# A change to a kernel

A Trainium2 kernel in raw Bass. Each change is traced through the code before it is run; then its result is given, and at the end why.

## The inputs

From the reference program:

~~~python
D_MODEL = 1024
BATCH = 1
SEQ = 256
DEPTH = 2
N_CONV_LAYERS = DEPTH // 2
N_ATTN_LAYERS = DEPTH - N_CONV_LAYERS
N_HEADS = 8
HEAD_DIM = D_MODEL // (2 * N_HEADS)
V_HEAD_DIM = 2 * HEAD_DIM
CONV_WIDTH = 31
FFN_CONV_WIDTH = 3
D_FF = ((8 * D_MODEL // 3 + 255) // 256) * 256
N_BUCKETS = 32
MAX_DISTANCE = 128
MAX_EXACT = N_BUCKETS // 2
Q_BLOCK = 128
EPS = 1e-6
N_MIXERS = 2
CHUNK = 64
RMS_EPS = 1e-6
RWKV_HEAD = 64
RWKV_HEADS = D_MODEL // RWKV_HEAD
DECAY_LORA = max(32, int(round(1.8 * D_MODEL ** 0.5 / 32)) * 32)
A_LORA = max(32, int(round(1.8 * D_MODEL ** 0.5 / 32)) * 32)
GATE_LORA = max(32, int(round(0.6 * D_MODEL ** 0.8 / 32)) * 32)
GN_EPS = 64e-5
N_SHIFT_MIX = 6
SGU_BLOCK = 128
D_SGU = D_MODEL
SGU_GROUPS = 8
SGU_GROUP_DIM = D_SGU // SGU_GROUPS
LN_EPS = 1e-5
D_FF_2 = -(-8 * D_MODEL // (3 * 256)) * 256
N_A = (DEPTH + 1) // N_MIXERS + (0 if N_MIXERS == 2 else 0)
N_B = DEPTH // N_MIXERS
_drawn_inputs = setup_inputs
def setup_inputs(seed=0):
    out = dict(first_inputs(seed))
    for name, value in second_inputs(seed + 1).items():
        if name != "x":
            out[name + "_2"] = value
    return out
def setup_inputs(seed=0):
    import zlib
    import numpy as np
    out = dict(_drawn_inputs(seed))
    spreads = {}
    factors = {'cm_b1': 2.966, 'rwkv_gn_b_2': 3.584, 'sgu_b_in_2': 4.847, 'sgu_ln_b_2': 8.0}
    for name, (base, spread) in spreads.items():
        noise = np.random.default_rng([zlib.crc32(name.encode()), seed]).standard_normal(out[name].shape)
        drawn = base * np.exp(spread * noise) if base else spread * noise
        out[name] = __import__('jax').numpy.asarray(drawn.astype(out[name].dtype))
    for name, factor in factors.items():
        out[name] = (out[name] * factor).astype(out[name].dtype)
    return out
~~~

## The kernel

This version passes the check below. Parts that the changes do not touch are left out, as marked.

~~~python
from contextlib import ExitStack
import math
import numpy as np
import concourse.bass as bass
from concourse import mybir
F32 = mybir.dt.float32
F32R = mybir.dt.float32r
ALU = mybir.AluOpType
ACT = mybir.ActivationFunctionType
AX_X = mybir.AxisListType.X
ds = bass.ds
P = 128
D = 1024
T = 256
DC = D // P
DFF = 2816
FC = DFF // P
# ... lines 18 to 36 left out
PHASES = [
    ("conv_up", 16, KT), ("conv_down", 8, KT), ("ffn0_up", 2 * FC, KT), ("ffn0_down", 16, KT_DOWN),
    ("att_v", 8, KT), ("att_k", 8, KT), ("att_q", 8, KT), ("att_out", 8, KT),
    ("ffn1_up", 2 * FC, KT), ("ffn1_down", 16, KT_DOWN),
    ("rw_r", 8, KT), ("rw_k", 8, KT), ("rw_v", 8, KT), ("rw_out", 8, KT),
    ("glu0_up", 2 * FC, KT), ("glu0_down", 16, KT_DOWN),
    ("sgu_v", 8, KT), ("sgu_u", 8, KT), ("sgu_out", 8, KT),
    ("glu1_up", 2 * FC, KT), ("glu1_down", 16, KT_DOWN),
]
NAMES = [n for n, _, _ in PHASES]
START, COUNT, TILES, OWN = {}, {}, {}, {}
# ... lines 48 to 59 left out
for _n, _per, _slots in (("conv_up", 4, 4), ("conv_down", 6, 3), ("ffn0_up", 1, 1), ("ffn0_down", 8, 4),
# ... lines 61 to 66 left out
def riders(name, i, r):
# ... lines 68 to 72 left out
    return [x for x in found if not isinstance(i, int) or x[0] < MODS]
SLOT_USERS = [m % SLOTS for m in range(MOD_START)]
for _n in RIDES:
    for _i in range(COUNT[_n] // SLOTS):
        SLOT_USERS += [s for r in range(SLOTS) for _, s, _ in riders(_n, _i, r)]
# ... lines 78 to 92 left out
CONSTS = [("ident", P), ("ones", P), ("eps", 3), ("heads", P), ("before", P), ("upto", P)] + [(f"level{n}", P) for n in range(7)] \
# ... lines 94 to 99 left out
NCONST = _at
EARLY = CCOL["heads"]
def constants():
# ... lines 103 to 107 left out
    put("ones", np.ones((P, P)))
# ... lines 109 to 119 left out
    put("whole_row", (np.arange(15)[None, :] == 7) * np.ones((P, 1)))
    put("future", np.repeat((np.arange(384)[None, :] < 127) * -1e30, 8, axis=0))
    return out
def program(nc, w8, w11, wmod, par, con, xin, relb, crow, lora_in, lora_out, sgu_ws, sgu_bs, out):
    scratch = nc.dram_tensor("rel_bias_rows", (HEADS, 384), F32, kind="Internal").ap()
    with ExitStack() as ctx:
        used = {}
        def S(name):
            if name not in used:
                used[name] = ctx.enter_context(nc.semaphore(name))
            return used[name]
        base = nc.sbuf_base + (-nc.sbuf_base) % 32
        top = [base]
# ... lines 133 to 145 left out
        con_sb = fixed("con_sb", [P, NCONST])
# ... lines 147 to 165 left out
        OH = at(2, "OH", [P, DC, T], F32R)
        OL = at(3, "OL", [P, DC, T], F32R)
        tmp = at(4, "tmp", [P, 4, 2, T])
        GH = at(5, "GH", [P, FC, T], F32R)
        GL = at(5, "GL", [P, FC, T], F32R, plus=4 * FC * T)
# ... lines 171 to 232 left out
        PS = [ctx.enter_context(nc.psum_tensor(f"ps{n}", [P, 512], F32)) for n in range(8)]
# ... lines 234 to 238 left out
        def const(name, width=P):
            return con_sb[:, CCOL[name]:CCOL[name] + width]
        eps, ln_eps, gn_eps = (con_sb[:, CCOL["eps"] + n:CCOL["eps"] + n + 1] for n in range(3))
        ident, ones, heads_ones = const("ident"), const("ones"), const("heads")
# ... lines 243 to 246 left out
        mod_done = S("mod_done")
# ... lines 248 to 250 left out
        for name in ("conv_up", "conv_down", "ffn0_up", "att_v", "att_q", "att_out", "ffn1_up", "rw_r", "rw_k",
                     "rw_v", "rw_out", "glu0_up", "sgu_v", "sgu_out", "glu1_up"):
# ... lines 253 to 255 left out
        UP = ["ffn0_up", "ffn1_up", "glu0_up", "glu1_up"]
        for k, name in enumerate(("ffn0_down", "ffn1_down", "glu0_down", "glu1_down")):
# ... lines 258 to 273 left out
        def wait(eng, sem, value):
            if isinstance(value, int) and value <= 0:
                return
            eng.wait_ge(sem, value)
        def bodies(eng, name, body, peel_first=False, peel_last=False):
            n = COUNT[name] // SLOTS
            a, b = int(peel_first), n - int(peel_last)
# ... lines 281 to 310 left out
        def _(sp):
            sp.dma_start(cond[:], crow.to_broadcast([P, D])).then_inc(S("c_landed"), 16)
            def load_mod(m, s, slots):
                wait(sp, mod_done, slot_free(m, s) if isinstance(m, int) else m - (slots - 1))
                sp.dma_start(modraw[:, s], wmod[ds(m, 1)].rearrange("a p n -> p (a n)")).then_inc(mod_landed[s], 16)
            def load_unit(name, i, r):
                kt = TILES[name]
                src = w8 if kt == KT else w11
                wait(sp, lo_made, START[name] - 3 + r + 4 * i)
                sp.dma_start(raw[:, r, 0:kt * P], src[ds(OWN[name] + 4 * i + r, 1)].rearrange("a p n -> p (a n)")
                             ).then_inc(raw_landed[r], 16)
            def load_riders(name, i, r):
                for m, s, _ in riders(name, i, r):
                    load_mod(m, s, RIDES[name][2])
            def distance_biases():
# ... lines 326 to 328 left out
                sp.wait_ge(mod_done, 96)
                skewed = bass.AP(tensor=scratch.tensor, offset=0, ap=[[1, P], [384, HEADS], [1, T]])
                sp.dma_start(biasrev[:], skewed).then_inc(S("bias_landed"), 16)
            def lora_weights():
                sp.wait_ge(evac_done, START["rw_r"])
# ... lines 334 to 340 left out
            after_four = {"att_q": distance_biases, "rw_r": lora_weights,
                          "sgu_v": gating_weights}
            sp.dma_start(X[:], xin.rearrange("p (c t) -> p c t", c=DC)).then_inc(x_landed, 16)
            for m in range(MOD_START):
                load_mod(m, m % SLOTS, SLOTS)
                if m == 0:
                    sp.dma_start(con_sb[:, 0:EARLY], con[:, 0:EARLY]).then_inc(con_landed, 16)
                if m == 1:
                    sp.dma_start(par_sb[:], par).then_inc(par_landed, 16)
            for r in range(LEAD):
                load_unit("conv_up", 0, r)
            def body(name, i):
                for r in range(SLOTS):
                    if r >= LEAD or name != "conv_up" or not isinstance(i, int):
                        load_unit(name, i, r)
                    if r == SLOTS - 1:
                        rides = name, i, 0
                    elif isinstance(i, int) and i == 0:
                        before = NAMES[max(NAMES.index(name) - 1, 0)]
                        rides = before, COUNT[before] // SLOTS - 1, r + 1
                    else:
                        rides = name, i - 1, r + 1
                    if rides[0] != name or r == SLOTS - 1 or not isinstance(i, int) or i:
                        load_riders(*rides)
            for name in NAMES:
                if name == "conv_down":
                    sp.dma_start(con_sb[:, EARLY:NCONST], con[:, EARLY:NCONST]).then_inc(S("rest_landed"), 16)
                    sp.dma_start(small[0:32, 16:24], relb).then_inc(S("rest_landed"), 16)
                if name in after_four:
                    body(name, 0)
                    after_four[name]()
                    body(name, 1)
                else:
                    bodies(sp, name, lambda i, last: body(name, i), peel_first=True)
            for c in range(DC):
                wait_x(sp, 7, c)
                sp.dma_start(out[:, c * T:(c + 1) * T], X[:, c]).then_inc(S("stored"), 16)
# ... lines 378 to 383 stand in the diff
                wait(pe, S("cv_ready"), c - 1)
                for j in range(PE_TAPS):
                    ins = pe.matmul(PS[5 + 2 * q][:, 0:T], diags[:, q, j],
                                    upad[:].rearrange("p c t -> p (c t)")[:, ds((PAD + T) * c + j, T)],
                                    start=(j == 0), stop=(j == PE_TAPS - 1))
                ins.then_inc(S("taps_done"), 1)
# ... lines 390 to 396 stand in the diff
                    for r in range(SLOTS):
                        u = start + 4 * i + r
                        k0 = kt * (r % 2) if down else 0
                        bank = PS[r - r % 2 if down else r]
                        pe.wait_ge(lo_made, u + 1)
                        if not (fresh and isinstance(i, int) and i == 0):
                            wait(pe, evac_done, u - 3)
                        elif r == 0:
                            pe.wait_ge(evac_done, start)
                        for k in range(kt):
                            if r == 0 or (down and r == 1):
                                pe.wait_ge(S("hidden_split") if down else operand_ready, ready_at[name] + k0 + k + 1)
                            w = slice(k * P, (k + 1) * P)
                            first = k == 0 and (not down or r % 2 == 0)
                            final = k == kt - 1 and (not down or r % 2 == 1)
# ... lines 412 to 423 stand in the diff
            def norm(n):
                sum_chunks(S("xsq_ready"), DC * n, SQ, T, S("xstat_done"))
            def first_layer(name, n):
                def between(i, r):
                    if isinstance(i, int) and i == 0 and r == 1:
                        pe.wait_ge(S("sq_added"), squares_added(n, True) + DC - 2)
                        pe.matmul(STAT[:, T:2 * T], ones, Y[:, 0], start=True, stop=False)
# ... lines 431 to 462 stand in the diff
                for g in range(count):
                    wait(pe, copied, g - len(banks) + 1)
                    for q in range(4):
                        ins = pe.transpose(PS[banks[g % len(banks)]][:, q * P:(q + 1) * P], src(g, q), ident)
                    ins.then_inc(done, 1)
            pe.wait_ge(evac_done, START["att_k"])
            transposes(4, lambda g, q: V[:, 4 * (g % 2) + q, (g // 2) * P:(g // 2 + 1) * P], (4, 5, 6, 7),
                       S("vt_copied"), S("vt_done"))
            layer("att_q", PH, PL)
            pe.wait_ge(evac_done, START["att_out"])
            pe.wait_ge(S("vt_copied"), 4)
            pe.matmul(PS[5][:, 0:2], ones, small[:, 2:4], start=True, stop=True).then_inc(S("lam_sum"), 1)
            NA = 2 * HEADS
            def scores(n):
                h, qb = n // 2, n % 2
                nk = P * (qb + 1)
                wait(pe, S("att_scaled"), n - 1)
                for c in range(2):
                    rows = slice(HEAD_DIM * c, HEAD_DIM * (c + 1))
                    ins = pe.matmul(PS[2 * (n % 2) + c][:, 0:nk], Q[rows, h, qb * P:(qb + 1) * P], K[rows, h, 0:nk],
                                    start=True, stop=True)
                ins.then_inc(S("att_scores"), 1)
            scores(0)
            for n in range(NA + 2):
                if n + 1 < NA:
                    scores(n + 1)
                if 1 <= n <= NA:
                    m = n - 1
                    pe.wait_ge(S("att_probs"), m + 1)
                    if m == 1:
                        pe.wait_ge(S("lam_ready"), 1)
                    wait(pe, S("aT_copied"), m - 1)
                    for kb in range(m % 2 + 1):
                        ins = pe.transpose(PS[4 + m % 2][:, kb * P:(kb + 1) * P], aa[:, m % 2, kb * P:(kb + 1) * P], ident)
                    ins.then_inc(S("aT_done"), 1)
                if n >= 2:
                    m = n - 2
                    pe.wait_ge(S("aT_copied"), m + 1)
                    wait(pe, S("o_copied"), m - 1)
                    for kb in range(m % 2 + 1):
                        ins = pe.matmul(PS[6 + m % 2][:, 0:P], VT[:, kb, (m // 2) * P:(m // 2 + 1) * P],
                                        aT[:, m % 2, kb * P:(kb + 1) * P], start=(kb == 0), stop=(kb == m % 2))
                    ins.then_inc(S("pv_done"), 1)
            for c in range(HEADS):
                pe.wait_ge(S("osq_ready"), c + 1)
# ... lines 508 to 524 stand in the diff
                                                       (2 * LORA + P, P, 3, 0)]):
                src = min(j, 2)
                for k in range(DC):
                    pe.wait_ge(S("xs_ready"), 3 * k + src + 1)
                    ins = pe.matmul(PS[bank][p0:p0 + width, 0:T], l1[:, k, c0:c0 + width], xs[src][:, k],
# ... lines 530 to 536 stand in the diff
                if b == 0:
                    ins = pe.matmul(bank[:, 0:T], l2[0:LORA, 0, c * P:(c + 1) * P], root[0:LORA, 0], start=True, stop=True)
                elif b == 1:
                    ins = pe.matmul(bank[:, 0:T], l2[LORA:P, 0, c * P:(c + 1) * P], root[LORA:P, 0], start=True, stop=True)
                else:
                    pe.matmul(bank[:, 0:T], l2[:, 1, c * P:(c + 1) * P], root[:, 1], start=True, stop=False)
                    ins = pe.matmul(bank[:, 0:T], l2[:, 2, c * P:(c + 1) * P], inv[:, 0], start=False, stop=True)
                ins.then_inc(S("lora2_done"), 1)
            layer("rw_k", RH2, RL2)
            pe_groups = [slice(2 * g, 2 * g + 2) for g in range(4)]
            def half_sums(dst, src, c):
                w = CCOL["half_row"] + 14 - 2 * c
                return pe.matmul(dst, con_sb[:, w:w + RH], src, start=(c == 0), stop=(c == DC - 1))
            def spread_halves(dst, head_rows, rows, c):
                return pe.matmul(dst, head_rows[:, c * P:(c + 1) * P], rows, start=True, stop=True)
            def kk_squares(i, r):
                k = 4 * i + r
                if 1 <= k < 5:
                    pe.wait_ge(S("lora2_used"), 3 * DC)
                    pe.wait_ge(S("kksq_ready"), k)
                    for c in (2 * k - 2, 2 * k - 1):
                        ins = half_sums(PS[4][0:RH, 0:T], BON[:, c], c)
                    if k == 4:
                        ins.then_inc(S("kkstat_done"), 1)
                if 6 <= k:
                    pe.wait_ge(S("kkinv_ready"), 1)
                    pe.wait_ge(S("head_rows_made"), 1)
                    for c in range(4 * (k - 6), 4 * (k - 6) + 4):
                        wait(pe, S("kk_ready"), c - 2)
                        spread_halves(PS[5 + c % 3][:, 0:T], head_rows_k, inv[0:RH, 0], c).then_inc(S("kk_spread"), 1)
            layer("rw_v", OH, OL, kk_squares, peel_first=True)
            pe.wait_ge(evac_done, START["rw_out"])
            def rw_src(g, q):
                if g < 4:
                    return V_[:, 4 * (g % 2) + q, (g // 2) * P:(g // 2 + 1) * P]
                return (Bt_ if g < 6 else Kt_)[:, 4 * (g % 2) + q, 0:P]
            def turn(g):
                wait(pe, S("rwt_copied"), g - 3)
                for q in range(4):
                    ins = pe.transpose(PS[g % 4][:, q * P:(q + 1) * P], rw_src(g, q), ident)
# ... lines 577 to 582 stand in the diff
                pe.matmul(PS[4 + g][:, :], heads_ones, BON[:, pe_groups[g]].rearrange("p c t -> p (c t)"),
                          start=True, stop=True).then_inc(S("bpsum_done"), 1)
            pe.wait_ge(S("rw_tilde"), 1)
            for g in range(4, 8):
                turn(g)
            pe.wait_ge(S("rwt_copied"), 8)
            def start_inverse(tb):
                for b in range(4):
                    n = 4 * tb + b
                    rows = slice(RN * (b % 2), RN * (b % 2 + 1))
                    if b < 2:
                        wait(pe, S("x_copied"), 24 * tb)
                    wait(pe, S("at_made"), n - 1)
                    for q in range(4):
                        c = 4 * (b // 2) + q
                        ins = pe.matmul(PS[b % 2][:, q * P:(q + 1) * P], Bt_[rows, c, tb * P:(tb + 1) * P],
                                        AR[rows, c, tb, 0], start=True, stop=True)
# ... lines 600 to 609 stand in the diff
            def x_part(tb, step):
                n, b = 24 * tb + step, step % 4
                pe.wait_ge(S("ml_made"), n + 1)
                if step < 4:
                    pe.wait_ge(S("t0_copied"), 4 * tb + b + 1)
                else:
                    pe.wait_ge(S("t_added"), n - 3)
                wait(pe, S("x_copied"), n - 1)
                for q in range(4):
                    ins = pe.matmul(PS[b % 2][:, q * P:(q + 1) * P], ML[:, b % 2, q], Tm[:, b, q], start=True, stop=True)
                ins.then_inc(S("x_done"), 1)
            def tx_part(tb, step):
                n, b, w = 24 * tb + step, step % 4, 2 << (step // 4)
                pe.wait_ge(S("x_copied"), n + 1)
                wait(pe, S("t_added"), n - 1)
                if step < 4:
                    pe.wait_ge(S("t0_copied"), 4 * tb + 4)
                for q in range(4):
                    x, tt = Xs[:, b % 2, q], TT[tb][:, b, q]
                    dst = [PS[2 + b % 2][:, 256 * h + q * RN:256 * h + (q + 1) * RN].rearrange("p (m w) -> p m w", w=w)
                           for h in range(2)]
                    if step < 20:
                        pe.matmul(dst[0], tt, x.rearrange("p (m two w) -> p m two w", two=2, w=w)[:, :, 0],
                                  start=True, stop=True)
                    ins = pe.matmul(dst[1], x, tt.rearrange("p (m two w) -> p m two w", two=2, w=w)[:, :, 1],
                                    start=True, stop=True)
                ins.then_inc(S("tx_done"), 1)
            def inverse_step(tb, step):
                x_part(tb, step)
                if step:
                    tx_part(tb, step - 1)
            def head(b, q):
                return 8 * (b // 2) + b % 2 + 2 * q
            def rows_of(b):
# ... lines 644 to 681 left out
                for q in range(4):
                    v = VR[:, tb, head(b, q) * RN:(head(b, q) + 1) * RN]
                    dst = PS[p][rows, q * P:(q + 1) * P]
                    pe.matmul(dst, Us[:, b % 2, q * RN:(q + 1) * RN], apb[:, b % 2, q], start=True, stop=False)
                    ins = pe.matmul(dst, v, apk[:, b % 2, q, P:2 * P], start=False, stop=(tb == 0))
                    if tb:
                        ins = pe.matmul(dst, SZ[:, head(b, q)], AR[:, 4 * (b // 2) + q, 1, 1], start=False, stop=True)
                ins.then_inc(S("yc_done"), 1)
                if tb == 0:
                    for q in range(4):
                        hd = slice(head(b, q) * RN, (head(b, q) + 1) * RN)
                        dst = PS[p + 1][rows, q * RN:(q + 1) * RN]
                        pe.matmul(dst, Btok[:, 0, hd], Us[:, b % 2, q * RN:(q + 1) * RN], start=True, stop=False)
                        ins = pe.matmul(dst, Btok[:, 1, hd], VR[:, 0, hd], start=False, stop=True)
                    ins.then_inc(S("state_done"), 1)
            part = {"gram": gram, "z": z_part, "u": u_part, "y": y_part}
            start_inverse(0)
            for step in range(24):
                inverse_step(0, step)
            tx_part(0, 23)
            start_inverse(1)
            pe.wait_ge(S("bon_ready"), 4)
            for step in range(24):
                inverse_step(1, step)
                if step % 6 in BESIDE:
                    part[BESIDE[step % 6]](0, step // 6)
            tx_part(1, 23)
            for what, b in SECOND_BLOCK:
                part[what](1, b)
            pe.wait_ge(S("yc_copied"), 8)
            for g in range(4):
                pe.matmul(PS[g][:, :], heads_ones, Yc[:, 2 * g:2 * g + 2].rearrange("p c t -> p (c t)"),
                          start=True, stop=True).then_inc(S("gnsum_done"), 1)
            for c in range(DC):
# ... lines 716 to 729 stand in the diff
            def gate_sums(i, r):
                if 4 * i + r == 0:
                    pe.wait_ge(evac_done, START["sgu_u"])
                    for c in range(DC):
                        ins = pe.matmul(STAT[:, 0:T], ones, Vs_[:, c], start=(c == 0), stop=(c == DC - 1))
                    ins.then_inc(S("sv_sum"), 1)
                if 4 * i + r == 3:
                    pe.wait_ge(S("ws_copied"), 2)
                    for c in range(DC):
                        pe.wait_ge(S("svsq_ready"), c + 1)
# ... lines 740 to 748 stand in the diff
                wait(pe, S("sgu_used"), g - 1)
# ... lines 750 to 758 stand in the diff
                u = START[name] + 4 * i + r + LEAD
                s = (r + LEAD) % SLOTS
                act.wait_ge(raw_landed[s], 16 * (START[name] // 4 + (r + LEAD) // SLOTS + 1) + 16 * i)
                wait(act, mm_done, u - 3)
                act.activation(hi[:, s, 0:kt * P], raw[:, s, 0:kt * P], ACT.Copy).then_inc(hi_made, 1)
            def layer(name, evacuate, peel_first=False):
                start, kt, nxt = START[name], TILES[name], next_tiles(name)
                def body(i, last):
                    for r in range(SLOTS):
                        if not (last and r >= LEAD):
                            weights_hi(name, i, r, kt)
                        elif nxt:
                            weights_hi(name, i, r, nxt)
                        evacuate(i, r, start + 4 * i + r)
                bodies(act, name, body, peel_first=peel_first or start == 0, peel_last=(nxt != kt or start == 0))
            def copy_out(dst, func=ACT.Copy, b=None):
                def evacuate(i, r, u):
                    act.wait_ge(mm_done, u + 1)
                    c = 4 * i + r
                    o = dst[:].rearrange("p c t -> p (c t)")[:, ds(T * c, T)]
                    if b is None:
                        ins = act.activation(o, PS[r][:, 0:T], func)
                    else:
                        ins = act.activation(o, PS[r][:, 0:T], func, bias=par_sb[:, ds(COL[b[0]] + b[1] + c, 1)])
                    ins.then_inc(evac_done, 1)
                return evacuate
            flatY, flatSQ = (x[:].rearrange("p c t -> p (c t)") for x in (Y, SQ))
            def with_square(down, biased=False):
                act.preload_act_table(ACT.Sqrt)
                def evacuate(i, r, u):
                    if down and r % 2 == 0:
                        return
                    act.wait_ge(mm_done, u + 1)
# ... lines 792 to 804 left out
            def scaled_hi(n, gain):
                for c in range(DC):
                    wait_x(act, n - 1, c)
                    act.activation(OH[:, c], X[:, c], ACT.Copy, scale=gain(c)).then_inc(S("oh_ready"), 1)
# ... lines 809 to 819 left out
            def norm(n, shifts=()):
                if n:
                    x_root(n)
                for dst, shift, base in shifts:
                    for c in range(DC):
                        act.wait_ge(S("ht_ready"), base + c + 1)
# ... lines 826 to 832 left out
            def conv_ffn_up(name, l):
# ... lines 834 to 846 left out
                layer(name, evacuate, peel_first=(l == 0))
            def glu_up(name, n):
                def evacuate(i, r, u):
                    q = r // 2
                    pair = pair0[name] + 2 * i + q
                    if r % 2:
                        if isinstance(i, int) and i == 0 and r == 1:
# ... lines 854 to 857 left out
                layer(name, evacuate, peel_first=True)
# ... lines 859 to 873 left out
            norm(0, [(OH, 0, 0)])
            def conv_up(i, r, u):
                if r % 2:
# ... lines 877 to 881 left out
                    if not (isinstance(i, int) and c == DC - 1):
# ... lines 883 to 889 left out
            for c in range(DC):
# ... lines 891 to 893 left out
                act.activation(OH[:, c], Y[:, c], ACT.Copy).then_inc(S("oh_ready"), 1)
            layer("conv_down", with_square(False, True))
            residual(0)
            norm(1, [(OH, 24, DC)])
            conv_ffn_up("ffn0_up", 0)
            layer("ffn0_down", with_square(True))
# ... lines 900 to 904 left out
            layer("att_v", values_root, peel_first=True)
# ... lines 906 to 911 left out
            layer("att_k", queries_hi, peel_first=True)
# ... lines 913 to 933 left out
                if n >= 2:
                    m = n - 2
                    act.wait_ge(S("pv_done"), m + 1)
                    act.activation(O[:, m // 2, (m % 2) * P:(m % 2 + 1) * P], PS[6 + m % 2][:, 0:P], ACT.Copy
                                   ).then_inc(S("o_copied"), 1)
                    if m % 2:
                        act.wait_ge(S("o_copied"), m + 1)
                        act.activation(SQ[:, m // 2], O[:, m // 2], ACT.Square).then_inc(S("osq_ready"), 1)
            take_root(root[0:HEADS, 0], PS[0][0:HEADS, 0:T], 1 / P, eps[0:HEADS], S("ostat_done"), 1, S("oroot_ready"))
            for c in range(DC):
                act.wait_ge(S("o_normed"), c + 1)
                act.activation(OH[:, c], O[:, c], ACT.Copy).then_inc(S("oh_ready"), 1)
            layer("att_out", with_square(False))
            residual(2)
            norm(3, [(OH, 48 + 24, 3 * DC)])
            conv_ffn_up("ffn1_up", 1)
            layer("ffn1_down", with_square(True))
            residual(3)
            norm(4)
            def mixed_hi(n, dst):
                for c in range(DC):
                    act.wait_ge(S("xt_ready"), DC * n + c + 1)
                    act.activation(dst[:, c], xt[:, c % 4], ACT.Copy).then_inc(S("xh_ready"), 1)
            mixed_hi(0, OH)
            layer("rw_r", copy_out(R_))
            mixed_hi(1, RH2)
            mixed_hi(2, OH)
            act.wait_ge(S("lora1_done"), 1)
            act.activation(root[0:LORA, 0], PS[0][0:LORA, 0:T], ACT.Tanh).then_inc(S("lora1_used"), 1)
            act.wait_ge(S("lora1_done"), 2)
            act.activation(root[LORA:P, 0], PS[1][LORA:P, 0:T], ACT.Copy).then_inc(S("lora1_used"), 1)
            act.wait_ge(S("lora1_done"), 3)
            act.activation(root[:, 1], PS[2][:, 0:T], ACT.Sigmoid).then_inc(S("lora1_used"), 1)
# ... lines 967 to 973 stand in the diff
                    ins = act.activation(W_[:, c], src, ACT.Sigmoid, bias=col("w0", c))
                elif b == 1:
                    ins = act.activation(A_[:, c], src, ACT.Sigmoid, bias=col("a0", c))
                else:
                    ins = act.activation(G_[:, c], src, ACT.Copy)
                ins.then_inc(S("lora2_used"), 1)
            def decays(i, r, u):
                copy_out(K_)(i, r, u)
                act.wait_ge(S("cum_ready"), 1)
                js = 2 * (4 * i + r), 2 * (4 * i + r) + 1
                for j in js:
                    act.activation(E1[:, j], cum[:, j], ACT.Exp, scale=-KAPPA, bias=mid[:, 0, j:j + 1]
                                   ).then_inc(S("e1_ready"), 1)
                for j in js:
                    act.wait_ge(S("e1_ready"), j + 1)
                    act.activation(E2[:, j], cum[:, j], ACT.Exp, scale=KAPPA, bias=mid[:, 1, j:j + 1]
                                   ).then_inc(S("e2_ready"), 1)
            def key_norms(i, r, u):
                copy_out(V_)(i, r, u)
                k = 4 * i + r
                act.activation(Kt_[:, k], A_[:, k], ACT.Identity, scale=col("k_a", k), bias=mid_ka[:, k:k + 1]
                               ).then_inc(S("key_scale"), 1)
                if k < 4:
                    act.wait_ge(S("kk_raw"), 2 * k + 2)
                    act.activation(BON[:, 2 * k:2 * k + 2], KK[:, 2 * k:2 * k + 2], ACT.Square).then_inc(S("kksq_ready"), 1)
                if k == 5:
                    act.wait_ge(S("kkstat_done"), 1)
                    act.activation(root[0:RH, 0], PS[4][0:RH, 0:T], ACT.Sqrt).then_inc(S("kkroot_ready"), 1)
            act.preload_act_table(ACT.Exp)
            layer("rw_k", decays, peel_first=True)
            act.preload_act_table(ACT.Sqrt)
            layer("rw_v", key_norms, peel_first=True)
            act.wait_ge(S("bp_ready"), DC)
# ... lines 1007 to 1056 left out
            for c in range(DC):
                act.wait_ge(S("yg_ready"), c + 1)
                act.activation(OH[:, c], Yc[:, c], ACT.Copy).then_inc(S("oh_ready"), 1)
            layer("rw_out", with_square(False))
# ... lines 1061 to 1063 left out
            layer("glu0_down", with_square(True))
# ... lines 1065 to 1077 left out
            layer("sgu_v", gating_out, peel_first=True)
# ... lines 1079 to 1091 left out
            layer("sgu_u", gate_norm, peel_first=True)
# ... lines 1093 to 1096 left out
            for c in range(DC):
                act.wait_ge(S("us_ready"), c + 1)
                act.activation(OH[:, c], Us_[:, c], ACT.Copy).then_inc(S("oh_ready"), 1)
            layer("sgu_out", with_square(False))
# ... lines 1101 to 1103 left out
            layer("glu1_down", with_square(True))
            residual(7)
        @block.vector
        def _(dve):
            chain = Chain(dve, S("dve_chain"))
            stt = dve.scalar_tensor_tensor
            def weights_lo(name, i, r, kt):
# ... lines 1111 to 1113 left out
                dve.tensor_tensor(lo[:, s, 0:kt * P], raw[:, s, 0:kt * P], hi[:, s, 0:kt * P].bitcast(F32), ALU.subtract
                                  ).then_inc(lo_made, 1)
            def mod_unit(m, s, landed):
                dve.wait_ge(mod_landed[s], 16 * landed)
                stt(out=modraw[:, s], in0=modraw[:, s], scalar=1.0, in1=cond[:], op0=ALU.mult, op1=ALU.mult,
                    accum_out=mod_sums[:, ds(m, 1)]).then_inc(mod_done, 1)
            def layer(name, evacuate=None, peel_all=False, peel_first=False):
                start, kt, nxt = START[name], TILES[name], next_tiles(name)
                def body(i, last):
                    for r in range(SLOTS):
                        if not (last and r >= LEAD):
                            weights_lo(name, i, r, kt)
                        elif nxt:
                            weights_lo(name, i, r, nxt)
                        if evacuate:
                            evacuate(i, r, start + 4 * i + r)
                        for m, s, landed in riders(name, i, r):
                            mod_unit(m, s, landed)
                if peel_all:
                    for i in range(COUNT[name] // SLOTS):
                        body(i, i == COUNT[name] // SLOTS - 1)
                else:
                    bodies(dve, name, body, peel_first=peel_first, peel_last=(nxt != kt))
# ... lines 1137 to 1153 left out
            def scaled_lo(c, gain):
                oh_count[0] += 1
                dve.wait_ge(S("oh_ready"), oh_count[0])
                stt(out=OL[:, c], in0=X[:, c], scalar=gain(c), in1=OH[:, c].bitcast(F32), op0=ALU.mult, op1=ALU.subtract
# ... lines 1158 to 1183 left out
            def modulation(first, count, done):
                dve.wait_ge(mod_done, done)
                chain.link(dve.tensor_tensor(mods[:, first:first + count], mod_sums[:, first:first + count],
                                             cols("mod_b", first, count), ALU.add))
            def scale_gain(n, which):
                l, k = divmod(n, 2)
                chain.link(stt(out=ngain[:, n], in0=mods[:, 48 * l + 8 + 24 * k:48 * l + 16 + 24 * k], scalar=1.0,
                               in1=cols("norm_g", which, DC), op0=ALU.add, op1=ALU.mult))
            def gate_gain(n, which):
                l, k = divmod(n, 2)
# ... lines 1194 to 1217 left out
            for c in range(DC):
                low_part(HT, OH, OL, c, 0)
# ... lines 1220 to 1254 left out
            for c in range(DC):
                stt(out=cv[:, c], in0=cv[:, c], scalar=col("cm_ln_g", c), in1=inv[:, 0], op0=ALU.mult, op1=ALU.mult
                    ).then_inc(S("cv_scaled"), 1)
                if c >= 3:
                    low_part(Y, OH, OL, c - 3)
            for c in range(DC - 3, DC):
                low_part(Y, OH, OL, c)
            layer("conv_down", peel_all=True)
# ... lines 1263 to 1266 left out
            norm(1, [(own_gain(ngain, 1), OH, OL, 24)])
            dve.wait_ge(S("rows_done"), 1)
            dve.tensor_tensor(xt[0:HEADS].rearrange("p a t -> p (a t)")[:, 0:384], PS[6][0:HEADS, 0:384],
                              con_sb[0:HEADS, CCOL["future"]:CCOL["future"] + 384], ALU.add).then_inc(S("bias_rows"), 1)
# ... lines 1271 to 1275 left out
            def conv_ffn_up(name, l):
# ... lines 1277 to 1291 left out
                layer(name, evacuate, peel_first=(l == 0))
            def glu_up(name, n):
                def evacuate(i, r, u):
# ... lines 1295 to 1297 left out
                    if isinstance(i, int) and i == 0 and r == 1:
# ... lines 1299 to 1305 left out
                layer(name, evacuate, peel_first=True)
            conv_ffn_up("ffn0_up", 0)
            layer("ffn0_down")
# ... lines 1309 to 1379 left out
            for c in range(DC + 2):
# ... lines 1381 to 1384 left out
                if c >= 2:
                    low_part(O, OH, OL, c - 2)
            layer("att_out")
            residual(2, own_gain(rgain, 2))
            norm(3, [(own_gain(ngain, 3), OH, OL, 48 + 24)])
            conv_ffn_up("ffn1_up", 1)
            layer("ffn1_down")
# ... lines 1392 to 1396 left out
            def mixed_operand(j, n, h, l):
                for c in range(DC + 2):
                    if c < DC:
                        dve.wait_ge(S("xx_ready"), c + 1)
                        dve.wait_ge(operand_ready, ready_at["rw_r"] + DC * n + c - 3)
# ... lines 1402 to 1409 left out
            mixed_operand(0, 0, OH, OL)
            layer("rw_r", low_rank_inputs, peel_all=True)
            mixed_operand(1, 1, RH2, RL2)
            dve.wait_ge(mm_done, START["rw_k"])
            mixed_operand(2, 2, OH, OL)
            dve.wait_ge(S("lora2_used"), 3 * DC)
            chain.link(dve.memset(cum[:, :, 0:1], 0.0))
            for j in range(2 * DC):
                chain.add(dve.tensor_tensor_scan(cum[:, j, 1:P + 1], ones, W_[:, j // 2, (j % 2) * P:(j % 2 + 1) * P], 0.0,
# ... lines 1419 to 1430 left out
                dve.tensor_tensor(KK[:, c], PS[5 + c % 3][:, 0:T], KK[:, c], ALU.mult).then_inc(S("kk_ready"), 1)
# ... lines 1432 to 1452 left out
            dve.wait_ge(evac_done, START["rw_out"])
# ... lines 1454 to 1469 left out
            def start_inverse(tb):
# ... lines 1471 to 1475 left out
                for b in range(4):
                    dve.wait_ge(S("tt_part"), 4 * tb + b + 1)
                    dve.tensor_tensor(TT[tb][:, b], TT[tb][:, b], over_heads(ident), ALU.add).then_inc(S("tt0_made"), 1)
# ... lines 1479 to 1486 left out
            both = con_sb[:, CCOL["before"]:CCOL["before"] + 2 * P].unsqueeze(1).to_broadcast([P, 2, 2 * P])
# ... lines 1488 to 1533 left out
            for c in range(DC + 1):
# ... lines 1535 to 1541 left out
                if c >= 1:
                    low_part(Yc, OH, OL, c - 1)
            layer("rw_out")
            residual(4, par_gain("norm_g2", DC), par_gain("norm_g2", 2 * DC))
            glu_up("glu0_up", 5)
            layer("glu0_down")
# ... lines 1548 to 1581 left out
            for g in range(DC):
# ... lines 1583 to 1588 left out
                if g:
                    low_part(Us_, OH, OL, g - 1)
            low_part(Us_, OH, OL, DC - 1)
            layer("sgu_out")
            residual(6, par_gain("norm_g2", 5 * DC), par_gain("norm_g2", 6 * DC))
            glu_up("glu1_up", 7)
            layer("glu1_down")
            residual(7, par_gain("norm_g2", 7 * DC))
        @block.gpsimd
        def _(pool):
# ... lines 1599 to 1611 left out
            flatH, flatL = (x[:].rearrange("p c t -> p (c t)") for x in (GH, GL))
# ... lines 1613 to 1688 left out
def kernel(**inputs):
# ... lines 1690 to 1724 left out
    arrays = {
        "w8": w8, "w11": w11, "wmod": wmod,
        "par": np.concatenate([given[n] for n, _ in PARAMS], 1),
# ... lines 1728 to 1747 left out
~~~

## The check

Each version is built for the chip and then run in the instruction-level simulator with its race detector on. The run must end, and the outputs must be finite and agree with the reference within bounds. A version can fail by a data race, a semaphore race, a deadlock, NaN or inf, wrong values, a read of memory that it has not written, or a refusal by the build. The simulator fills memory that was never written with NaN and refuses most reads of bytes that still belong to an earlier tile.

## Change 1, to the kernel above

~~~diff
--- before.py
+++ after.py
@@ -378,6 +378,9 @@
             sp.wait_ge(S("stored"), 16 * DC)
         @block.tensor
         def _(pe):
+            def keep_busy(n, bank, width=T):
+                for _ in range(n):
+                    pe.matmul(PS[bank][:, 0:width], ones, con_sb[:, 0:width], start=True, stop=True)
             def early_taps(c, q):
                 pe.wait_ge(S("diags_made"), c + 1)
                 pe.wait_ge(evac_done, 2 * c + 2)
@@ -390,7 +393,7 @@
             def between_conv_units(i, r):
                 if r % 2 == 0 and not (isinstance(i, int) and 2 * i + r // 2 == 0):
                     early_taps(2 * i + (r // 2 - 1), (r // 2 + 1) % 2)
-            def layer(name, oh, ol, between=None, peel_first=False, fresh=False):
+            def layer(name, oh, ol, between=None, peel_first=False, fresh=False, beside=0):
                 kt, start = TILES[name], START[name]
                 down = kt == KT_DOWN
                 def body(i, last):
@@ -412,12 +415,16 @@
                             pe.matmul(bank[:, 0:T], lo[:, r, w], oh[:, k0 + k], start=first, stop=False)
                             pe.matmul(bank[:, 0:T], hi[:, r, w], ol[:, k0 + k], start=False, stop=False)
                             ins = pe.matmul(bank[:, 0:T], hi[:, r, w], oh[:, k0 + k], start=False, stop=final)
+                            if beside and isinstance(i, int) and i == 0 and r == 0 and k < kt - 1:
+                                keep_busy(1, 7, beside)
                         ins.then_inc(mm_done, 1)
                         if between:
                             between(i, r)
                 bodies(pe, name, body, peel_first=(start == 0) or peel_first)
             def sum_chunks(ready, base, src, columns, done):
                 for c in range(DC):
+                    if base and c:
+                        keep_busy(1, 7)
                     pe.wait_ge(ready, base + c + 1)
                     ins = pe.matmul(STAT[:, columns:columns + T], ones, src[:, c], start=(c == 0), stop=(c == DC - 1))
                 ins.then_inc(done, 1)
@@ -431,32 +438,40 @@
                         pe.wait_ge(S("xsq_ready"), DC * (n + 1))
                         pe.matmul(STAT[:, T:2 * T], ones, Y[:, DC - 1], start=False, stop=True
                                   ).then_inc(S("xstat_done"), 1)
-                layer(name, OH, OL, between, peel_first=True, fresh=True)
-            def out_layer(name, oh, ol, n):
+                layer(name, OH, OL, between, peel_first=True, fresh=True, beside=T)
+            def out_layer(name, oh, ol, n, then):
                 layer(name, oh, ol)
                 pe.wait_ge(S("sq_added"), squares_added(n, False) + DC - 2)
                 pe.matmul(STAT[:, 0:T], ones, SQ[:, 0], start=True, stop=False)
                 pe.wait_ge(S("ysq_ready"), DC * (n + 1))
                 pe.matmul(STAT[:, 0:T], ones, SQ[:, DC - 1], start=False, stop=True).then_inc(S("ystat_done"), 1)
+                keep_busy(then, 7)
             pe.wait_ge(con_landed, 16)
             norm(0)
+            pe.wait_ge(mod_done, 11)
+            keep_busy(14, 7)
             layer("conv_up", OH, OL, between_conv_units)
+            keep_busy(5, 6)
             early_taps(DC - 1, 1)
             for c in range(DC):
                 pe.wait_ge(S("cv_ready"), c + 1)
                 ins = pe.matmul(STAT[:, 0:T], ones, cv[:, c], start=(c == 0), stop=(c == DC - 1))
             ins.then_inc(S("cv_sum"), 1)
+            keep_busy(2, 0)
             for c in range(DC):
                 pe.wait_ge(S("cvsq_ready"), c + 1)
                 ins = pe.matmul(PS[6][:, 0:T], ones, SQ[:, c], start=(c == 0), stop=(c == DC - 1))
             ins.then_inc(S("cv_var"), 1)
-            out_layer("conv_down", OH, OL, 0)
+            keep_busy(9, 0)
+            out_layer("conv_down", OH, OL, 0, 0)
             pe.wait_ge(S("rest_landed"), 32)
             pe.matmul(PS[6][0:HEADS, 0:384], small[0:32, 16:24], con_sb[0:32, CCOL["bucket"]:CCOL["bucket"] + 384],
                       start=True, stop=True).then_inc(S("rows_done"), 1)
+            keep_busy(15, 7)
             norm(1)
-            layer("ffn0_up", OH, OL)
-            out_layer("ffn0_down", GH, GL, 1)
+            keep_busy(8, 7)
+            layer("ffn0_up", OH, OL, peel_first=True, beside=P)
+            out_layer("ffn0_down", GH, GL, 1, 19)
             first_layer("att_v", 2)
             layer("att_k", OH, OL)
             def transposes(count, src, banks, copied, done):
@@ -508,17 +523,20 @@
                 w = CCOL["whole_row"] + 7 - c
                 ins = pe.matmul(PS[0][0:HEADS, 0:T], con_sb[:, w:w + HEADS], SQ[:, c], start=(c == 0), stop=(c == HEADS - 1))
             ins.then_inc(S("ostat_done"), 1)
+            keep_busy(4, 7)
             pe.wait_ge(S("oinv_ready"), 1)
             for c in range(HEADS):
                 wait(pe, S("o_normed"), c - 2)
                 pe.matmul(PS[1 + c % 3][:, 0:T], ident[0:HEADS, c:c + 1].to_broadcast([HEADS, P]), inv[0:HEADS, 0],
                           start=True, stop=True).then_inc(S("o_spread"), 1)
-            out_layer("att_out", OH, OL, 2)
+            out_layer("att_out", OH, OL, 2, 8)
             norm(3)
-            layer("ffn1_up", OH, OL)
-            out_layer("ffn1_down", GH, GL, 3)
+            keep_busy(8, 7)
+            layer("ffn1_up", OH, OL, peel_first=True, beside=P)
+            out_layer("ffn1_down", GH, GL, 3, 8)
             norm(4)
-            layer("rw_r", OH, OL)
+            keep_busy(18, 7)
+            layer("rw_r", OH, OL, peel_first=True, beside=P)
             pe.wait_ge(S("lora_landed"), 32)
             pe.wait_ge(evac_done, START["rw_k"])
             for j, (c0, width, bank, p0) in enumerate([(0, LORA, 0, 0), (LORA, LORA, 1, LORA), (2 * LORA, P, 2, 0),
@@ -530,7 +548,7 @@
                                     start=(k == 0), stop=(k == DC - 1))
                 ins.then_inc(S("lora1_done"), 1)
             for j in range(3 * DC):
-                b, c = divmod(j, DC)
+                c, b = divmod(j, 3)
                 bank = PS[4 + j % 4]
                 pe.wait_ge(S("lora1_used"), [1, 2, 4][b])
                 wait(pe, S("lora2_used"), j - 3)
@@ -577,6 +595,7 @@
                 ins.then_inc(S("rwt_done"), 1)
             for g in range(4):
                 turn(g)
+            keep_busy(16, 4)
             pe.wait_ge(S("kk_ready"), DC)
             for g in range(4):
                 pe.wait_ge(S("bp_ready"), 2 * g + 2)
@@ -600,10 +619,11 @@
                     ins.then_inc(S("at_done"), 1)
                 for b in range(4):
                     n = 4 * tb + b
-                    pe.wait_ge(S("tt0_made"), n + 1)
                     if b < 2:
                         wait(pe, S("t_added"), 24 * tb)
                     wait(pe, S("t0_copied"), n - 1)
+                    keep_busy(1 if b else 3, 2 + b % 2)
+                    pe.wait_ge(S("tt0_made"), n + 1)
                     for q in range(4):
                         ins = pe.transpose(PS[2 + b % 2][:, q * P:(q + 1) * P], TT[tb][:, b, q], ident)
                     ins.then_inc(S("t0_done"), 1)
@@ -716,14 +736,15 @@
                 pe.wait_ge(S("gnsq_ready"), c // 2 + 1)
                 ins = half_sums(PS[4][0:RH, 0:T], GQ[:, c], c)
             ins.then_inc(S("gnvar_done"), 1)
+            keep_busy(5, 7)
             pe.wait_ge(S("gninv_ready"), 1)
             pe.wait_ge(S("head_rows_made"), 2)
             for c in range(DC):
                 wait(pe, S("gn_scaled"), c - 2)
                 spread_halves(PS[5 + c % 3][:, 0:T], head_rows_y, inv[0:RH, 0], c).then_inc(S("gn_spread"), 1)
-            out_layer("rw_out", OH, OL, 4)
+            out_layer("rw_out", OH, OL, 4, 12)
             first_layer("glu0_up", 5)
-            out_layer("glu0_down", GH, GL, 5)
+            out_layer("glu0_down", GH, GL, 5, 12)
             first_layer("sgu_v", 6)
             pe.wait_ge(S("sgu_landed"), 32)
             transposes(2, lambda g, q: wsr[:, 4 * g + q], (6, 7), S("ws_copied"), S("ws_done"))
@@ -740,9 +761,11 @@
                         ins = pe.matmul(PS[6][:, 0:T], ones, SQ[:, c], start=(c == 0), stop=(c == DC - 1))
                     ins.then_inc(S("sv_var"), 1)
             layer("sgu_u", OH, OL, gate_sums, peel_first=True)
+            keep_busy(8, 0)
             pe.wait_ge(S("vn_ready"), DC)
             transposes(4, lambda g, q: Vs_[:, 4 * (g % 2) + q, (g // 2) * P:(g // 2 + 1) * P], (4, 5, 6, 7),
                        S("vnt_copied"), S("vnt_done"))
+            keep_busy(4, 0)
             pe.wait_ge(S("vnt_copied"), 4)
             pe.wait_ge(S("wsT_ready"), 1)
             for g in range(DC):
@@ -750,9 +773,9 @@
                 for n in range(2):
                     ins = pe.matmul(PS[6 + g % 2][:, n * P:(n + 1) * P], VNT[:, n, g], wsT[:, g], start=True, stop=True)
                 ins.then_inc(S("spatial_done"), 1)
-            out_layer("sgu_out", OH, OL, 6)
+            out_layer("sgu_out", OH, OL, 6, 12)
             first_layer("glu1_up", 7)
-            out_layer("glu1_down", GH, GL, 7)
+            out_layer("glu1_down", GH, GL, 7, 0)
         @block.scalar
         def _(act):
             def weights_hi(name, i, r, kt):
@@ -967,7 +990,7 @@
             act.wait_ge(S("lora1_done"), 4)
             act.activation(inv[:, 0], PS[3][:, 0:T], ACT.Sigmoid).then_inc(S("lora1_used"), 1)
             for j in range(3 * DC):
-                b, c = divmod(j, DC)
+                c, b = divmod(j, 3)
                 act.wait_ge(S("lora2_done"), j + 1)
                 src = PS[4 + j % 4][:, 0:T]
                 if b == 0:
~~~

### Trace

1. The diff in order.
 - `keep_busy(n, bank, width)`: PE matmuls of `ones` by `con_sb[:, 0:width]` into `PS[bank]`, no semaphore.
 - `layer(..., beside)`: one such matmul into bank 7 after each k of the first unit, k < kt-1.
 - `sum_chunks`: one into bank 7 before the ready waits, when base and c are nonzero.
 - `first_layer` passes beside=T; `out_layer` takes `then` and ends with bank 7 fillers.
 - Conv part: new wait `mod_done` 11; fillers in banks 7, 6, 0, 0, 7.
 - ffn0/ffn1 up and rw_r: `peel_first`, beside=P, fillers in 7.
 - Attention: 4 fillers in 7 after `ostat_done`.
 - lora2 loops on PE and ACT: `b, c = divmod(j, DC)` becomes `c, b = divmod(j, 3)`.
 - rw: 16 fillers in 4; `tt0_made` wait moved below two waits with fillers in 2 and 3; 5 fillers in 7 after `gnvar_done`.
 - sgu: 8 fillers in 0 after sgu_u, 4 in 0 after the transposes; final `then` values.

2. Operands of the filler. ident is columns 0..127 and ones 128..255, then eps takes 3, so EARLY = 259. Width is T = 256 or P = 128, so only columns 0..255 are read. `pe.wait_ge(con_landed, 16)` precedes the first call, and that DMA covers 0:259. The later DMA writes 259 onwards. 256 fp32 columns fit one 2 KiB bank, and SBUF in, PSUM out is legal for TensorE. No NaN enters.

3. Could `pe.wait_ge(mod_done, 11)` hang? SP loads MOD_START units before any conv weight, and DVE counts them. The value of MOD_START is left out. The first norm's gain uses mods 8..15 and its shift 0..7, so 16 must be summed before conv_up's operand; that points to 11 being reached without PE's conv_up matmuls. No cycle is visible.

4. Does a filler clear an open accumulation group? By the Trainium skill on PSUM, `first_mm` clears bits across its bank only. `beside` sits inside a group in bank 0 (r = 0, up layers) and writes bank 7. In `sum_chunks` the open group is in STAT. STAT's line is left out. It is used beside PS[6] for the variance, while taps in 5 and 7 are live in conv_up; bank 4 fits every use, and nothing printed places it in bank 7.

5. Conv fillers. The 14 in bank 7 come before any tap. The 5 in bank 6 precede any printed use of bank 6. Bank 7's last tap, c = 7, is read by the maker of cv; PE waits `cv_ready` 8 before norm(1)'s fillers. Bank 0 after `cv_sum`: `early_taps(7, 1)` waits evac_done 16, all conv_up evacuations, so bank 0 has no reader left. PS[6] `rows_done` is read by DVE, while the next fillers go to 7.

6. Attention, bank 7. PV for odd m writes PS[7], and ACT copies it with `o_copied`, then squares under a wait on it into `osq_ready`. PE waits osq_ready 8 before the 4 fillers, so all copies are done. Earlier, fillers of att_v in bank 7 precede the vt transposes on the same engine, whose matmuls complete in program order.

7. lora2 order. j = 0: W c=0, bank 4; j = 1: A c=0, bank 5; j = 2: G c=0, bank 6, wait lora1_used 4; j = 4: c=1, b=1, bank 4 after lora2_used 1; j = 23: c=7, b=2, bank 7. ACT decodes j the same way, reads PS[4 + j % 4], and finishes its four lora1 increments before the loop. Each of the 24 (b, c) pairs occurs once. Does a consumer use a partial count that assumed W first? DVE waits `3 * DC`, as does PE in `kk_squares`. Pool's lines are left out, so nothing printed breaks, but this place stays less than fully visible.

8. `peel_first` on three layers: body gets i = 0 as an int. With fresh False, PE still takes `wait(pe, evac_done, u - 3)`. The runs of i are the same, only unrolled once. Closed.

9. Bank 4 with 16 fillers. Its last reader is ACT's Sqrt of PS[4] at k = 5, which yields `kkroot_ready`, followed by the inverse; PE waited `kkinv_ready` at k = 6. The spreads use 5, 6, 7. PE's own bpsum group 0 follows later with start=True.

10. `start_inverse`: fillers now precede `tt0_made`. Did that wait protect bank 2 or 3? tb = 0, b = 0: the previous contents are turn(6), and `rwt_copied` 8 was waited. b = 1: turn(7), same wait. b = 2, n = 2: `t0_copied` 1 frees bank 2. b = 3: t0_copied 2 frees bank 3. tb = 1, b = 0, 1: `t_added` 24 ends all tx reads of both banks, and t0_copied 3 and 4 cover the last t0 tiles. b = 2: t0_copied 5. The transposed source `TT` is still behind `tt0_made`. The moved wait needs nothing from the fillers. Order holds.

11. Bank 7 after `gnvar_done`. bpsum group 3 was in bank 7, read before `bon_ready` 4. Later parts using high banks feed y, and PE waited `yc_copied` 8. The rw_out fillers follow a layer needing all of Yc, hence the gn_scaled reads. The ffn and glu down layers use banks 0 and 2 only, so their `then` fillers in 7 meet no reader.

12. `keep_busy(8, 0)` right after sgu_u is the sharpest place. Bank 0 last held unit s+4 (s = START["sgu_u"]). The last layer wait is evac_done ≥ s+4, which covers only up to unit s+3. Can PE overwrite unit s+4 before its evacuation? Unit s+7 also needs `lo_made` s+8, whose hi part ACT makes. The branch `last and r >= LEAD` switches to the next layer's kt exactly where r + LEAD reaches 4, so LEAD = 2. ACT makes hi of s+7 in body i = 1, r = 1, after `evacuate(1, 0, s+4)`. The Trainium skill says ScalarE's queue is strict FIFO, so hi_made follows that read, and DVE's subtract needs that hi. PE's s+7 matmuls thus come after bank 0's read, provided gate_norm evacuates in its own call. Its body is left out; the printed framework places the evacuation there.

13. `keep_busy(4, 0)` comes after `vn_ready` 8 with no new bank 0 writer read by anyone. The 12 in bank 7 after sgu_out follow OH/OL from Us, which follow the reads of PS[6 + g % 2]. The earlier ws transposes in 7 were copied by `ws_copied` 2.

14. Weighing. The riskiest access is the bank 0 filler after sgu_u, closed by ACT's order through hi_made and lo_made s+8; next is the lora2 order against unseen Pool waits. No printed line yields a fault, so a pass is the forecast, with some doubt for those two places.

Verdict before the run: it passes the check (chance of passing: 77 in 100).

### Result

The version passed the check. It also gave the right result on a Trainium2 chip.

## Why change 1 passed

A near version failed with a data race:

~~~text
PsumBankConflict: PSUM bank conflict (core 0): PE WRITE(ps7) and the earlier DVE READ(ps7) both use PSUM bank 7, partitions 0-31, and nothing orders them: the earlier instruction is DVE instruction #1081 and engine PE is only synchronized with DVE instructions through #1080.
Prior Instruction I-12330 : DVE TensorTensor wait:S[kk_spread]>=6 out=[dt.float32@KK_108_set+1280:[[2048, 128], [1, 256]]] in=[dt.float32@ps7_set:[[512, 128], [1, 256]], dt.float32@KK_108_set+1280:[[2048, 128], [1, 256]]] op=AluOpType.mult  update:S[kk_ready]++1
[cut]
~~~

From that version to this one:

~~~diff
--- before.py
+++ after.py
@@ -596,5 +596,5 @@
             for g in range(4):
                 turn(g)
-            keep_busy(16, 7)
+            keep_busy(16, 4)
             pe.wait_ge(S("kk_ready"), DC)
             for g in range(4):
@@ -618,13 +618,11 @@
                                         AR[rows, c, tb, 0], start=True, stop=True)
                     ins.then_inc(S("at_done"), 1)
-                keep_busy(3, 2 + 4 * (1 - tb))
                 for b in range(4):
                     n = 4 * tb + b
-                    if b:
-                        keep_busy(1, 6 - 4 * tb if b < 2 else 7)
-                    pe.wait_ge(S("tt0_made"), n + 1)
                     if b < 2:
                         wait(pe, S("t_added"), 24 * tb)
                     wait(pe, S("t0_copied"), n - 1)
+                    keep_busy(1 if b else 3, 2 + b % 2)
+                    pe.wait_ge(S("tt0_made"), n + 1)
                     for q in range(4):
                         ins = pe.transpose(PS[2 + b % 2][:, q * P:(q + 1) * P], TT[tb][:, b, q], ident)
~~~

The easiest place to break is `keep_busy(16, 4)` after the four `turn(g)` calls: it precedes `pe.wait_ge(S("kk_ready"), DC)`. The near version had `keep_busy(16, 7)` there.

The spreads write `PS[5 + c % 3]`, so bank 7 holds c = 2 and c = 5. The message's DVE read waits `kk_spread` 6 and writes KK at +1280 = 5 × 256, so it is c = 5. The last wait in the spread loop is c - 2 = 5 at c = 7, which covers only reads c = 0 to 4. That matches synchronization through #1080 but not #1081. The wait for 8 comes after the fillers.

Bank 4 takes no spread. Its late reader is ACT's Sqrt into `root`, at k = 5 in `key_norms`. ACT's evacuations for k = 6 and 7 follow it, and ScalarE is strict FIFO by the Trainium skill. `pe.wait_ge(evac_done, START["rw_out"])` before the turns therefore covers it. The earlier `lora2_used` wait for 24 covers the low-rank reads.

The deciding rule comes from the message: a PE write and a DVE read of one bank and partitions need an order. The skill's PSUM page says such an overlap raises a collision error on the chip. The near version on a chip: not run.

The trace in hindsight. The decisive step is 9. It puts the 16 fillers in bank 4, names the Sqrt as last reader and notes that the spreads use 5, 6 and 7. It closes the read through `kkinv_ready`, whose producer is not printed; the `evac_done` wait closes it on printed lines. Step 14 ranked the bank 0 filler after sgu_u and the lora2 order higher, though the near failure sat at step 9's place.

Steps 3, 4, 7, 11 and 12 rest partly on left-out lines: MOD_START, STAT's bank, Pool's waits, the high-bank parts and `gate_norm`. The pass settles these doubts for the simulator, and the chip run gave the right result.

To carry over. When filler matmuls are added to a PSUM bank, take that bank's last reader and check that a wait already passed on PE reaches that very read; a rotating loop's final wait, here `c - 2`, leaves its last reads uncovered.
